# A change to a kernel

A Trainium2 kernel in raw Bass. Each change is traced through the code before it is run; then its result is given, and at the end why.

## The inputs

From the reference program:

~~~python
D_MODEL = 2048
BATCH = 1
SEQ = 256
DEPTH = 1
DEC_BATCH = 8
DEC_SEQ = 4
PAST_LEN = 2048
PAGE_SIZE = 128
MIX_WIDTH = D_MODEL
A_WIDTH = MIX_WIDTH // 2
A_GROUPS = 8
A_GROUP_DIM = A_WIDTH // A_GROUPS
A_CHUNK = 128
B_HEADS = 8
B_KEY_DIM = (MIX_WIDTH - A_WIDTH) // B_HEADS
B_VAL_DIM = B_KEY_DIM
B_WIDTH = B_HEADS * B_VAL_DIM
CONV_W = 4
CONV_DIM = 2 * B_HEADS * B_KEY_DIM + B_WIDTH
DN_CHUNK = 64
IN_DIM = 2 * A_WIDTH + CONV_DIM + B_WIDTH + 2 * B_HEADS
N_GROUPS = 4
EXPERTS_PER_GROUP = 8
N_EXPERTS = N_GROUPS * EXPERTS_PER_GROUP
TOP_K = 2
D_EXPERT = D_MODEL // 4
MOE_BLOCK = 128
PLE_DIM = 256
EPS = 1e-6
kernel_name = "hymba_chunkmlp_gdn_hmoe_ple_step"
~~~

The reference program's inputs, by name, type and shape:

~~~text
x_prompt: float32 [1, 256, 2048]
x_sample: float32 [8, 4, 2048]
state_conv: float32 [1, 8, 3, 3072]
state_delta: float32 [1, 8, 8, 128, 128]
p_prompt: float32 [1, 1, 256, 256]
p_sample: float32 [1, 8, 4, 256]
g_mix: float32 [1, 2048]
w_in: float32 [1, 2048, 6160]
w_s: float32 [1, 8, 128, 128]
b_s: float32 [1, 8, 128]
g_v: float32 [1, 8, 128]
conv_w: float32 [1, 4, 3072]
a_log: float32 [1, 8]
dt_bias: float32 [1, 8]
g_out: float32 [1, 128]
w_out: float32 [1, 2048, 2048]
g_ffn: float32 [1, 2048]
w_group: float32 [1, 2048, 4]
b_group: float32 [1, 4]
w_router: float32 [1, 2048, 32]
b_router: float32 [1, 32]
w_gate: float32 [1, 32, 2048, 512]
w_up: float32 [1, 32, 2048, 512]
w_down: float32 [1, 32, 512, 2048]
g_ple: float32 [1, 2048]
w_ple_gate: float32 [1, 2048, 2048]
w_ple: float32 [1, 256, 2048]
g_final: float32 [2048]
~~~

## The kernel

This version passes the check below. Parts that the changes do not touch are left out, as marked.

~~~python
from contextlib import ExitStack
import numpy as np
import concourse.bass as bass
from concourse import mybir
F32 = mybir.dt.float32
I32 = mybir.dt.int32
ALU = mybir.AluOpType
ACT = mybir.ActivationFunctionType
AX = mybir.AxisListType.X
P = 128
D_MODEL = 2048
KT = D_MODEL // P
PROMPT = 256
SEQS, SEQ_LEN = 8, 4
SAMPLE = SEQS * SEQ_LEN
TOK = PROMPT + SAMPLE
TILES = ((0, 128), (128, 128), (256, SAMPLE))
HEADS = 8
WIDTH = 1024
# ... lines 20 to 23 left out
RAW = PAD + PROMPT + SEQS * SROW
S_AT = PAD + PROMPT
LEVELS = 7
EXPERTS, GROUPS, PER_GROUP = 32, 4, 8
D_EXP = 512
CAP = 64
PAIRS = EXPERTS // 2
MAX_ROUNDS = -(-TOK // CAP)
PLE = 256
EPS = 1e-6
SLOTS, SLOT = 12, 2048
PIECES = 6
Q, K, V, VA, U, Z = range(PIECES)
MOE_SLOT = 16 % SLOTS
RING_BASE = [(HEADS if s < PIECES else 0) + (2 if s < MOE_SLOT else 1) for s in range(SLOTS)]
TAIL_SLOTS = SLOTS - 2
# ... lines 40 to 45 stand in the diff
    row, col = a[:, None], a[None, :]
    same = (row // SEQ_LEN) == (col // SEQ_LEN)
    parts = [("ident", row == col), ("triu", row <= col), ("before", row < col), ("ones", row >= 0 * col),
             ("causal", row >= col), ("strict", row > col),
             ("low0", (row % 2 == 1) & (col == row - 1))]
    for lev in range(LEVELS):
        b = 1 << lev
        parts.append((f"mt{lev}", (col // b % 2 == 1) & (row // b == col // b - 1)))
    parts += [("iota", np.broadcast_to(np.arange(CAP)[None, :], (P, CAP))),
              ("iota99", np.broadcast_to(99 + np.arange(EXPERTS)[None, :], (P, EXPERTS))),
# ... lines 56 to 62 stand in the diff
        at += m.shape[1]
    return np.concatenate([m.astype(np.float32) for _, m in parts], axis=1)
N_CONST = _constants().shape[1]
AHEAD = 4
FILL = [15, 9, 12, 9] + [3, 2] * 5 + [2, 2] + [4, 4, 4, 4, 3]
# ... lines 68 to 71 left out
def tail_slot(c):
    return (MOE_SLOT + c % TAIL_SLOTS) % SLOTS
# ... lines 74 to 81 left out
def trunk(nc, d, o):
    ctx = ExitStack()
    with ctx:
        def sb(name, shape, dt=F32):
            return ctx.enter_context(nc.sbuf_tensor(name, shape, dt))
        def sem(name):
            return ctx.enter_context(nc.semaphore(name))
        def sems(*names):
            return {n: sem(n) for n in names}
# ... lines 91 to 93 left out
        hn = hb[:, :].rearrange("p (t d) -> p t d", t=3)
# ... lines 95 to 97 left out
        ps = ctx.enter_context(nc.psum_tensor("ps", [P, 8, 512], F32))
        def C(name, rows=P, cols=None):
            at, n = CONSTS[name]
            return cst[0:rows, at:at + (cols or n)]
        def slot(s):
            return ring[:, s * SLOT:(s + 1) * SLOT]
# ... lines 104 to 117 left out
        gT = sb("gT", [P, 3, KT])
        gJ = sb("gJ", [P, KT])
# ... lines 120 to 135 left out
        pre = sb("pre", [P, 8, 3, 8])
        ab = sb("ab", [P, 3, 16])
        more = sb("more", [P, 1152])
# ... lines 139 to 206 left out
        lnm, lns, lnr, lnq = (sb(n, [P, 3]) for n in ("lnm", "lns", "lnr", "lnq"))
        zero = sb("zero", [P, 1])
        eps = sb("eps", [P, 1])
        flat = mixT[:, :, :].rearrange("p k n -> p (k n)")
        wd = Carve((flat[:, D_MODEL:], KT * TOK - D_MODEL))
        lgT = more[0:GROUPS + EXPERTS, 3 * PLE:3 * PLE + TOK]
        lg = wd(3, GROUPS + EXPERTS)
        rt = wd(9, 3, EXPERTS)
        rc = wd(12, 3)
        asg = sb("asg", [P, 3, EXPERTS])
        rankm = sb("rankm", [P, 3, EXPERTS + 2])
        wt = sb("wt", [P, 3, EXPERTS + 2])
# ... lines 219 to 224 stand in the diff
        hx = we(2, 4, CAP)
        xT = we(KT, P)
        gu = we(2, D_EXP)
        sg = we(2, 4, CAP)
        Pm = we(3, 2 * CAP)
        WP = we(3, 2 * CAP)
        wpT = sb("wpT", [P, TOK])
        wf = Carve((flat, KT * TOK))
        sig = wf(4, 512)
        pin = more[:, 0:3 * PLE].rearrange("p (t n) -> p t n", t=3)
# ... lines 235 to 241 left out
        ring_in = [sem(f"ring_in{s}") for s in range(SLOTS)]
        ld = sems("ld_const", "ld_x0", "ld_x1", "ld_x2", "ld_small", "ld_route", "ld_conv")
        vec_chain, act_chain = sem("vec_chain"), sem("act_chain")
        outs = sem("outs")
        norm = sems("ss_zero", "rstd", "hnorm", "tile_T", "tile_out_v", "tile_out_a")
        dec = sems("prep_mm", "prep_v", "prep_a")
        E = sems("st_ld", "w_ld", "s0_ld", "st_T", "st_in", "vaT_T", "conv_r", "cs_r", "cs_T",
                 "cs_cp", "cs_st", "va_st", "s2_st", "sn_st", "qkv_r", "sq_r", "ss_mm", "qk_r", "tok_mm", "dd_r", "D_r",
                 "tok_cp", "A_r", "AT_mm", "QKT_r", "NT_r", "W_r", "dS_mm", "W_T", "WT_r", "Wrep", "WTs_r", "ln_d",
                 "ln_sq", "vn_r", "mixA_mm", "mixA_r", "uw_mm", "uw_cp", "WQ_r", "S1_mm", "S1_r", "SQ_mm", "wS_mm",
                 "vn1_r", "vnT_r", "vnTT", "Vm_r", "vns_r", "o_mm", "S2_r", "Sn_r", "os_p", "os_r", "osq_r", "oss_mm", "rn_r", "or_r",
                 "mixB_r")
        lev_mm, lev_cp, lev_x, lev_new = sem("lev_mm"), sem("lev_cp"), sem("lev_x"), sem("lev_new")
# ... lines 255 to 263 stand in the diff
        conv_in = d["state_conv"].rearrange("l b r n -> (l b r) n")
        s_in = d["state_delta"].rearrange("l b h k v -> (l h) k b v")
        w_out = d["w_out"].rearrange("l (k p) n -> p (l k) n", p=P)
        w_pg = d["w_ple_gate"].rearrange("l (k p) n -> p (l k) n", p=P)
# ... lines 268 to 279 left out
        block = ctx.enter_context(nc.Block())
        @block.sync
        def _(sp):
# ... lines 283 to 287 left out
            def load_piece(s, col):
                sp.dma_start(slot(s).rearrange("p (k n) -> p k n", k=KT),
                             w_in[:, :, bass.ds(col, P)]).then_inc(ring_in[s], 16)
            def load_state(cols):
                for s in range(3):
                    sp.dma_start(stt[0:SEQS * PAD, s, :], conv_in[:, bass.ds(cols[s], P)]).then_inc(E["st_ld"], 16)
# ... lines 294 to 300 left out
            def load_delta(h):
                sp.dma_start(Sold, s_in[bass.ds(h, 1)].rearrange("a k b v -> (a k) b v")).then_inc(E["s0_ld"], 16)
            for s in range(PIECES):
                load_piece(s, piece_col[s])
            sp.wait_ge(norm["tile_T"], KT)
# ... lines 306 to 311 left out
            def head(h, pieces, inputs):
                snap = (lambda v: v) if isinstance(h, int) else sp.snap
                c = [snap(h * P + s * WIDTH) for s in range(3)]
                c1 = [snap(h * P + (P + s * WIDTH)) for s in range(3)]
                h1 = snap(h + 1)
                def piece(i):
                    if i < pieces:
                        n, s = divmod(AHEAD + i, PIECES)
                        at = snap(h * PIECES + (AHEAD + i + 1))
                        col = snap(h * P + ((1 + n) * P + piece_col[s]))
# ... lines 322 to 326 left out
                sp.wait_ge(norm["tile_T"], KT)
                sp.wait_ge(E["cs_cp"], h1)
                for s in range(3):
                    sp.dma_start(cv_p[:, bass.ds(c[s], P)], csT[0:PAD, s, :]).then_inc(E["cs_st"], 16)
                    sp.dma_start(cv_s[:, bass.ds(c[s], P)], csT[PAD:PAD + SEQS * PAD, s, :]).then_inc(E["cs_st"], 16)
# ... lines 332 to 334 left out
                sp.dma_start(va_s[:, bass.ds(c[0], P)], vn[0:SAMPLE, 2, :]).then_inc(E["va_st"], 16)
# ... lines 336 to 341 left out
                sp.dma_start(sd_p[bass.ds(h, 1)].rearrange("a k v -> (a k) v"), S2).then_inc(E["s2_st"], 16)
                piece(4)
                sp.wait_ge(E["Sn_r"], h1)
                sp.dma_start(sd_s[bass.ds(h, 1)].rearrange("a k b v -> (a k) b v"), Snew).then_inc(E["sn_st"], 16)
# ... lines 346 to 352 left out
            for c in range(16):
# ... lines 354 to 363 left out
                else:
                    sp.wait_ge(G["out_used"], c - SLOTS + 1)
                sp.dma_start(slot(s).rearrange("p (k n) -> p k n", k=2),
                             w_out[:, 2 * kk:2 * kk + 2, half * 1024:(half + 1) * 1024]).then_inc(ring_in[s], 16)
            def expert_of(c):
                return c // 8 if c < 16 else (c - 16) % 2
            def expert_chunk(c, e):
                r = c % 8 if c < 16 else (c - 16) // 2
                if c < 16:
                    src = (w_gate, w_up)[r % 2][bass.ds(e, 1), r // 2]
                else:
                    src = w_down[bass.ds(e, 1), r]
                s = (MOE_SLOT + c) % SLOTS
                sp.dma_start(slot(s), src.rearrange("a p n -> (a p) n")).then_inc(ring_in[s], 16)
            def gate_chunk(c):
                half, kk = divmod(c, 8)
                sp.dma_start(slot(tail_slot(c)).rearrange("p (k n) -> p k n", k=2),
                             w_pg[:, 2 * kk:2 * kk + 2, half * 1024:(half + 1) * 1024]).then_inc(ring_in[tail_slot(c)], 16)
# ... lines 382 to 387 stand in the diff
                with sp.Fori(0, PAIRS - 1) as it:
                    for c in range(24):
                        e = sp.snap(it * 2 + ((0 if c < 12 else 2) + expert_of((c + 12) % 24)))
                        first_down = 16 - 12
                        if c != first_down + 1:
                            k = sp.snap(r * (24 * PAIRS) + it * 24 + (c + (2 if c == first_down else 1)))
                            sp.wait_ge(M["used"], k)
                        expert_chunk((c + 12) % 24, e)
                for c in range(SLOTS):
                    k = sp.snap(r * (24 * PAIRS) + (24 * (PAIRS - 1) + c + 1))
                    sp.wait_ge(M["used"], k)
                    expert_chunk(c + 12, EXPERTS - 2 + expert_of(c + 12))
                k = [sp.snap(r * (24 * PAIRS) + (24 * (PAIRS - 1) + 12 + c + 1)) for c in range(SLOTS)]
                with sp.If(sp.snap(r + 1) < rounds):
                    for c in range(SLOTS):
                        sp.wait_ge(M["used"], k[c])
                        expert_chunk(c, expert_of(c))
                with sp.Else():
                    for c in range(TAIL_SLOTS):
                        sp.wait_ge(M["used"], k[c])
                        gate_chunk(c)
                    sp.wait_ge(M["used"], k[SLOTS - 1])
# ... lines 410 to 414 left out
            sp.dma_start(gfin[:, :], d["g_final"].rearrange("(a n) -> a n", a=1).to_broadcast([P, D_MODEL])).then_inc(F["gf_in"], 16)
            sp.wait_ge(F["y_r"], 1)
            sp.dma_start(y_p[:, 0, :], y[0]).then_inc(outs, 16)
            sp.wait_ge(F["y1_r"], 1)
            sp.dma_start(y_p[:, 1, :], y[1]).then_inc(outs, 16)
# ... lines 420 to 425 stand in the diff
                return pe.matmul(out, lhsT, rhs, start=start, stop=stop)
            def tr(out, in_, n):
                return pe.transpose(out, in_, C("ident", n, n))
            def tile_transposes(ph, src, ks, banks):
                for k in ks:
                    if k >= len(banks):
                        at = k - len(banks)
                        pe.wait_ge(norm["tile_out_a" if at % 2 else "tile_out_v"], 8 * ph + at // 2 + 1)
                    for t, (off, n) in enumerate(TILES):
                        last = tr(ps[:, banks[k % len(banks)], off:off + n], src[0:n, t, k * P:(k + 1) * P], n)
                    last.then_inc(norm["tile_T"], 1)
            def transposed(ph):
                pe.wait_ge(norm["tile_out_v"], 8 * (ph + 1))
                pe.wait_ge(norm["tile_out_a"], 8 * (ph + 1))
            pe.wait_ge(ld["ld_const"], 16)
            pe.wait_ge(ld["ld_conv"], 16 * 4)
            tr(ps[:, 7, 0:96], cwr[:, :], 96)
            tr(ps[:, 7, 96:96 + 3 * KT], grow[:, :], 3 * KT).then_inc(dec["prep_mm"], 1)
            pe.wait_ge(dec["prep_v"], 1)
            pe.wait_ge(norm["hnorm"], 3)
            tile_transposes(0, hn, range(KT), range(8))
            transposed(0)
            class Projection:
                def __init__(self, pieces):
                    self.at, self.pieces = 0, pieces
                def go(self, n):
                    for _ in range(min(n, KT * len(self.pieces) - self.at)):
                        i, k = divmod(self.at, KT)
                        self.at += 1
                        s, landed, emptied = self.pieces[i]
                        if k == 0:
                            pe.wait_ge(ring_in[s], landed)
# ... lines 458 to 477 left out
            def head(h, fill):
# ... lines 479 to 517 left out
                mm(ps[:, 2, PROMPT:TOK], gcol[0:SAMPLE, 2, :], C("btriu", SAMPLE)).then_inc(E["tok_mm"], 1)
# ... lines 519 to 569 left out
                mm(ps[:, 6, PROMPT:TOK], kbg[0:SAMPLE, 2, :], XTs[0:SAMPLE, :]).then_inc(E["uw_mm"], 1)
# ... lines 571 to 584 left out
                pe.transpose(ps[0:SAMPLE, 5, 0:P], vnTs, C("ident")).then_inc(E["vnTT"], 1)
# ... lines 586 to 591 left out
                mm(ps[:, 4, PROMPT:TOK], vns[0:SAMPLE, :], QKTs[0:SAMPLE, :]).then_inc(E["o_mm"], 1)
# ... lines 593 to 608 left out
            def dense(src, in_sem, in_value, used, slot_of, half, between=None):
                for kk in range(8):
# ... lines 611 to 627 left out
                    last.then_inc(used, 1)
                    if between:
                        between(kk)
            def routed(k):
                if k == 0:
                    pe.wait_ge(G["smp_add"], 1)
# ... lines 634 to 637 left out
                if k:
                    pe.wait_ge(norm["tile_out_v" if k % 2 else "tile_out_a"], 8 + (k - 1) // 2 + 1)
                    return mm(ps[0:GROUPS + EXPERTS, 7, 0:TOK], wr[:, k - 1, :], hT[:, k - 1, :], k == 1, k == KT)
            for half in range(2):
                if half:
                    pe.wait_ge(G["out_add"], 1)
                    pe.wait_ge(G["smp_cp"], 1)
# ... lines 645 to 647 left out
            pe.wait_ge(G["out_add"], 2)
            pe.wait_ge(G["smp_add"], 2)
            for k in range(KT // 2, KT + 1):
                last = routed(k)
            last.then_inc(R["lgT_mm"], 1)
            pe.wait_ge(R["lgT_r"], 1)
            for t, (off, n) in enumerate(TILES):
                last = tr(ps[0:n, 0, t * 36:(t + 1) * 36], lgT[:, off:off + n], GROUPS + EXPERTS)
            last.then_inc(R["route_mm"], 1)
            pe.wait_ge(R["asg_r"], 1)
# ... lines 658 to 660 left out
            mm(ps[:, 1, 32:64], C("before"), a1, False, True)
            mm(ps[0:SAMPLE, 1, 64:96], C("ones", P, SAMPLE), a0, True, False)
            mm(ps[0:SAMPLE, 1, 64:96], C("ones", P, SAMPLE), a1, False, False)
            mm(ps[0:SAMPLE, 1, 64:96], C("before", SAMPLE, SAMPLE), a2, False, True)
# ... lines 665 to 764 stand in the diff
            pe.wait_ge(F["p_in"], 32)
            for t, (off, n) in enumerate(TILES):
                for k in range(2):
                    last = tr(ps[:, 5 + k, off:off + n], pin[0:n, t, k * P:(k + 1) * P], n)
            last.then_inc(F["pT_T"], 1)
            def embedding(half, kk):
# ... lines 771 to 776 left out
                c0 = half * 1024 + n * 512
                for t, (off, m) in enumerate(TILES):
# ... lines 779 to 792 left out
        def _(act):
            def f(out, in_, func=ACT.Copy, **kw):
                return act.activation(out, in_, func, **kw)
# ... lines 796 to 816 left out
            def tiles_out(ph, k0=0, k1=KT, banks=range(8)):
                for k in range(k0 + 1, k1, 2):
                    act.wait_ge(norm["tile_T"], KT * ph + k + 1)
                    f(hT[:, k, :], ps[:, banks[k % len(banks)], 0:TOK], scale=gT[:, ph, k:k + 1]).then_inc(norm["tile_out_a"], 1)
            act.wait_ge(norm["ss_zero"], 1)
# ... lines 822 to 834 left out
            def piece_out(s, this, before):
                bank = ps[:, s % 2, :]
# ... lines 837 to 971 left out
            for half in range(2):
                act.wait_ge(G["out_used"], 8 * (half + 1))
                if half:
                    act.wait_ge(G["smp_add"], 1)
                sample_copies(G["smp_cp"])
                if not half:
                    act.wait_ge(G["out_add"], 1)
                    act.wait_ge(G["smp_add"], 1)
# ... lines 980 to 985 left out
            act.wait_ge(G["out_add"], 2)
            act.wait_ge(G["smp_add"], 2)
            act.wait_ge(G["smp_cp"], 2)
# ... lines 989 to 993 left out
            act.wait_ge(R["lgT_mm"], 1)
            f(lgT, ps[0:GROUPS + EXPERTS, 7, 0:TOK]).then_inc(R["lgT_r"], 1)
            ac.wait()
            for t in range(3):
                last = f(rs2[:, t:t + 1], ss[:, t:t + 1], ACT.Ln, scale=1.0 / D_MODEL, bias=ln_b[:, t:t + 1])
            ac(last)
            ac.wait()
            f(rs2[:, :], rs2[:, :], ACT.Exp, scale=-0.5).then_inc(norm["rstd"], 1)
            act.wait_ge(norm["rstd"], 2)
            for t, (_, n) in enumerate(TILES):
                f(hn[0:n, t, :], x[0:n, t, :], scale=rs2[0:n, t:t + 1]).then_inc(norm["hnorm"], 1)
            act.wait_ge(R["route_in"], 1)
            f(rt[:, 1, :, 0:4], rt[:, 0, :, 0:4], ACT.Exp).then_inc(R["route_exp"], 1)
            act.wait_ge(R["route_in"], 2)
# ... lines 1008 to 1045 stand in the diff
            for k in range(2):
                last = f(pT[:, k, :], ps[:, 5 + k, 0:TOK])
            last.then_inc(F["pT_r"], 1)
            rms()
            act.wait_ge(norm["rstd"], 3)
            def gates(t):
                f(sig[:, 2 * t:2 * t + 2, :], ps[:, 2 * t:2 * t + 2, :], ACT.Sigmoid, scale=rs2[:, t:t + 1]).then_inc(F["sg_r"], 1)
            for half in range(2):
# ... lines 1054 to 1060 left out
                f(smp[0:SAMPLE, 0:2, :], smp[0:SAMPLE, 0:2, :], ACT.Sigmoid, scale=rs2[0:SAMPLE, 2:3]).then_inc(F["ssg_r"], 1)
            rms(lambda t: squares[t], lambda t: act.wait_ge(F["x_new"], 3 + t + 1))
            act.wait_ge(norm["rstd"], 4)
            act.wait_ge(F["xg_r"], 2)
            f(y[1], y[1], scale=rs2[:, 1:2]).then_inc(F["y1_r"], 1)
        @block.vector
        def _(v):
            ch = Chain(v, vec_chain)
            ts, tt, st, cp = v.tensor_scalar, v.tensor_tensor, v.scalar_tensor_tensor, v.tensor_copy
# ... lines 1070 to 1073 left out
            def normalised_rows():
                for t, (_, n) in enumerate(TILES):
                    ts(hn[0:n, t, :], x[0:n, t, :], rs2[0:n, t:t + 1], None, ALU.mult).then_inc(norm["hnorm"], 1)
            def tiles_out(ph, k0=0, k1=KT, banks=range(8)):
                for k in range(k0, k1, 2):
                    v.wait_ge(norm["tile_T"], KT * ph + k + 1)
                    ts(hT[:, k, :], ps[:, banks[k % len(banks)], 0:TOK], gT[:, ph, k:k + 1], None, ALU.mult).then_inc(norm["tile_out_v"], 1)
            v.memset(eps[:, :], EPS)
            v.memset(lnr[:, :], 1.0)
            v.memset(ss_a[:, :], 1.0)
            v.memset(ss[:, :], 1.0).then_inc(norm["ss_zero"], 1)
            v.memset(lnm[:, :], 0.0)
# ... lines 1086 to 1093 stand in the diff
            cp(gT[:, :, :], ps[:, 7, 96:144].rearrange("p (a k) -> p a k", a=3)).then_inc(dec["prep_v"], 1)
            v.wait_ge(dec["prep_v"], 1)
            for t in range(3):
                v.wait_ge(ld[f"ld_x{t}"], 16)
            v.wait_ge(norm["rstd"], 1)
# ... lines 1099 to 1102 left out
            cp(ab[:, 0:2, :], ps[:, 2, 0:32].rearrange("p (t c) -> p t c", t=2))
            ch(cp(ab[0:SAMPLE, 2, :], ps[0:SAMPLE, 2, 32:48]))
            ch.wait()
            for t in range(3):
                last = tt(pre[:, 1, t, :], ab[:, t, 0:HEADS], dtb[:, :], ALU.add)
            ch(last)
            ch.wait()
            st(out=pre[:, 2], in0=pre[:, 1], scalar=-1.0, in1=pre[:, 1], op0=ALU.mult, op1=ALU.max).then_inc(dec["prep_v"], 1)
# ... lines 1111 to 1129 left out
            tt(pre[0:SAMPLE, 7, 2], pre[0:SAMPLE, 6, 2], pre[0:SAMPLE, 5, 2], ALU.subtract).then_inc(dec["prep_v"], 1)
# ... lines 1131 to 1138 left out
            def head(h, loop):
# ... lines 1140 to 1155 left out
                cp(cs[:, :, PAD:].rearrange("p s (b c) -> p s b c", c=PAD), raw_s[:, :, :, SEQ_LEN:]).then_inc(E["cs_r"], 1)
# ... lines 1157 to 1294 left out
            for half in range(2):
                c0 = half * 1024
                v.wait_ge(G["out_used"], 8 * (half + 1))
                for t in range(2):
                    for n in range(2):
                        xs = x[:, t, c0 + n * 512:c0 + (n + 1) * 512]
                        last = tt(xs, xs, ps[:, 2 * t + n, :], ALU.add)
                last.then_inc(G["out_add"], 1)
                v.wait_ge(G["smp_cp"], half + 1)
                xs = x[0:SAMPLE, 2, c0:c0 + 1024].rearrange("p (n c) -> p n c", n=2)
                ch(tt(xs, xs, smp[0:SAMPLE, 0:2, :], ALU.add))
                ch.wait()
                tt(xs, xs, smp[0:SAMPLE, 2:4, :], ALU.add).then_inc(G["smp_add"], 1)
                if not half:
                    tiles_out(1, 0, KT // 2, D_BANKS)
            v.wait_ge(G["out_add"], 2)
            v.wait_ge(G["smp_add"], 2)
# ... lines 1312 to 1317 left out
            v.wait_ge(norm["rstd"], 2)
            v.wait_ge(R["route_mm"], 1)
# ... lines 1320 to 1338 left out
            tt(rt[:, 0, :, 0:4], gl, c3(rc[:, 0, :], GROUPS), ALU.subtract).then_inc(R["route_in"], 1)
# ... lines 1340 to 1354 left out
            tt(rc[:, 4, :], rc[:, 6, :], rc[:, 3, :], ALU.subtract).then_inc(R["route_in"], 1)
            tt(asg[:, :, :], rt[:, 7], rt[:, 8], ALU.add).then_inc(R["asg_r"], 1)
            v.wait_ge(R["route_exp"], 1)
            seq(lambda: v.tensor_reduce(rc[:, 7, :], rt[:, 1, :, 0:4], AX, ALU.add),
                lambda: v.reciprocal(rc[:, 2, :], rc[:, 7, :]))
            v.wait_ge(R["route_exp"], 2)
# ... lines 1361 to 1367 left out
            v.wait_ge(R["asg_r"], 1)
            v.wait_ge(R["route_mm"], 2)
# ... lines 1370 to 1375 left out
            for q in range(1, MAX_ROUNDS):
                last = ts(rnd[:, q:q + 1], cnt[:, :], float(CAP * q), None, ALU.is_gt)
# ... lines 1378 to 1380 left out
            seq(lambda: v.tensor_reduce(cnt[:, :], rnd[:, :], AX, ALU.add))
            cp(rnd_i[:, :], cnt[:, :]).then_inc(R["rounds_r"], 1)
            v.wait_ge(R["rounds_r"], 1)
            rounds = v.value_load(rnd_i[0:1, 0:1], min_val=1, max_val=MAX_ROUNDS)
            def one_hots(e0):
                for t, (_, n) in enumerate(TILES):
                    for ex in range(2):
                        last = ts(Pm[0:n, t, ex * CAP:(ex + 1) * CAP], C("iota", n), rankm[0:n, t, bass.ds(e0 + ex, 1)],
                                  None, ALU.is_equal)
                last.then_inc(M["P_r"], 1)
            def weighted(e0):
                for t, (_, n) in enumerate(TILES):
                    for ex in range(2):
# ... lines 1394 to 1453 stand in the diff
            for half in range(2):
                c0 = half * 1024
                for n in range(2):
                    for t, (_, m) in enumerate(TILES):
                        v.wait_ge(F["pp_mm"], half * 6 + n * 3 + t + 1)
                        cp(tmp[0:m, t, n * 512:(n + 1) * 512], ps[0:m, 5 + t, :]).then_inc(F["pp_r"], 1)
                v.wait_ge(F["pp_r"], 6 * (half + 1))
                for t, (_, m) in enumerate(TILES):
                    if t == 1:
                        v.wait_ge(F["sigs_r"], half + 1)
                        tt(smp[0:SAMPLE, 0:2, :], smp[0:SAMPLE, 0:2, :], smp[0:SAMPLE, 2:4, :], ALU.add).then_inc(F["ssum"], 1)
                    if t < 2:
                        v.wait_ge(F["sg_r"], 2 * half + t + 1)
                        gate = sig[:, 2 * t:2 * t + 2, :]
                    else:
                        v.wait_ge(F["ssg_r"], half + 1)
                        gate = smp[0:SAMPLE, 0:2, :]
# ... lines 1471 to 1473 left out
                    xs = x[0:m, t, c0:c0 + 1024]
                    tt(xs, xs, tmp[0:m, t, :], ALU.add).then_inc(F["x_new"], 1)
# ... lines 1476 to 1480 left out
            v.wait_ge(norm["rstd"], 4)
            for t in (0, 2):
                n = TILES[t][1]
                ts(y[t][0:n, :], y[t][0:n, :], rs2[0:n, t:t + 1], None, ALU.mult).then_inc(F["y_r"], 1)
# ... lines 1485 to 1504 left out
~~~

## The check

Each version is built for the chip and then run in the instruction-level simulator with its race detector on. The run must end, and the outputs must be finite and agree with the reference within bounds. A version can fail by a data race, a semaphore race, a deadlock, NaN or inf, wrong values, a read of memory that it has not written, or a refusal by the build. The simulator fills memory that was never written with NaN and refuses most reads of bytes that still belong to an earlier tile.

## Change 1, to the kernel above

~~~diff
--- before.py
+++ after.py
@@ -40,6 +40,7 @@
 V_CHAIN, A_CHAIN = 19, 4
 D_BANKS = (5, 6)
 FAR = 1e6
+NO_ROW = 4096.0
 CONSTS = {}
 def _constants():
     a = np.arange(P)
@@ -56,7 +57,9 @@
               ("rep", row == a[None, :SAMPLE] % SEQ_LEN),
               ("seq", row // SEQ_LEN == np.arange(SEQS)[None, :]),
               ("btriu", (same & (row <= col))[:, :SAMPLE]), ("ball", same[:, :SAMPLE]),
-              ("bcausal", (same & (row >= col))[:, :SAMPLE]), ("bstrict", (same & (row > col))[:, :SAMPLE])]
+              ("bcausal", (same & (row >= col))[:, :SAMPLE]), ("bstrict", (same & (row > col))[:, :SAMPLE]),
+              ("token", row + P * np.arange(3)[None, :] - NO_ROW),
+              ("last_row", np.where(row == P - 1, TOK - 1.0, NO_ROW))]
     at = 0
     for name, m in parts:
         CONSTS[name] = (at, m.shape[1])
@@ -219,6 +222,9 @@
         cnt = sb("cnt", [P, 1])
         rnd = sb("rnd", [P, MAX_ROUNDS])
         rnd_i = sb("rnd_i", [P, 1], I32)
+        zero_p, passed = sb("zero_p", [1, 2]), sb("passed", [1, 2])
+        slot_row = sb("slot_row", [P, 1], I32)
+        h2_rows = nc.dram_tensor("h2_rows", (TOK, D_MODEL), F32).ap()
         we = Carve((flat, KT * TOK), (hT[:, :, :].rearrange("p k n -> p (k n)"), KT * TOK))
         xg = we(D_MODEL)
         yx = we(D_MODEL)
@@ -255,9 +261,8 @@
         piece_mm, piece_ev = sem("piece_mm"), sem("piece_ev")
         G = sems("out_used", "out_add", "smp_cp", "smp_add")
         R = sems("lgT_mm", "lgT_r", "route_mm", "route_in", "route_exp", "asg_r", "rounds_r")
-        M = sems("P_r", "WP_r", "wpt_T", "wpt_cp", "s0", "s1", "gT0", "gT1", "silu0", "silu1", "h0", "h1",
-                 "gathA", "gathB", "rank_r", "xgA_v", "xgB_v", "xgA_a", "xgB_a", "y_v", "y_a", "xT_T", "xT_r",
-                 "c0", "c1", "c2", "add0", "add1", "add2", "used", "moe_v")
+        M = sems("h2_st", "P_r", "WP_r", "idx_mm", "idx_r", "gath", "wpt_T", "wpt_cp", "s0", "s1", "gT0", "gT1", "silu0", "silu1",
+                 "h0", "h1", "xT_T", "xT_v", "xT_a", "y_mm", "y_v", "y_a", "c", "add", "used", "rank_r", "xg_zero", "go", "moe_v")
         F = sems("p_in", "pT_T", "pT_r", "gate_used", "sigs_r", "ssum", "sg_r", "ssg_r", "pp_mm", "pp_r", "x_new", "xg_r",
                  "y_r", "y1_r", "gf_in", "wp_in")
         w_in = d["w_in"].rearrange("l (k p) n -> p (l k) n", p=P)
@@ -382,6 +387,9 @@
             for c in range(SLOTS):
                 sp.wait_ge(G["out_used"], c + 16 - SLOTS + 1)
                 expert_chunk(c, expert_of(c))
+            for t, (off, n) in enumerate(TILES):
+                sp.wait_ge(norm["hnorm"], 3 + t + 1)
+                sp.dma_start(h2_rows[off:off + n, :], hn[0:n, t, :]).then_inc(M["h2_st"], 16)
             sp.wait_ge(R["rounds_r"], 1)
             rounds = sp.value_load(rnd_i[0:1, 0:1], min_val=1, max_val=MAX_ROUNDS)
             with sp.Fori(0, rounds) as r:
@@ -420,6 +428,33 @@
             sp.wait_ge(F["y_r"], 2)
             sp.dma_start(y_s, y[2][0:SAMPLE, :]).then_inc(outs, 16)
             sp.wait_ge(outs, 48)
+        @block.gpsimd
+        def _(pool):
+            pool.wait_ge(G["out_used"], 16)
+            pool.memset(zero_p[:, :], 0.0).then_inc(M["go"], 1)
+            pool.memset(xg, 0.0).then_inc(M["xg_zero"], 1)
+            pool.wait_ge(M["xg_zero"], 1)
+            pool.wait_ge(M["h2_st"], 16 * 3)
+            pool.wait_ge(R["rounds_r"], 1)
+            rounds = pool.value_load(rnd_i[0:1, 0:1], min_val=1, max_val=MAX_ROUNDS)
+            def gather():
+                pool.indirect_dma_start(xg, None, h2_rows, bass.IndirectOffsetOnAxis(ap=slot_row[:, 0:1], axis=0),
+                                        bounds_check=TOK - 1, oob_is_err=False).then_inc(M["gath"], 16)
+            with pool.Fori(0, rounds) as r:
+                first = pool.snap(r * PAIRS + 1)
+                pool.wait_ge(M["go"], first)
+                pool.wait_ge(M["idx_r"], first)
+                pool.tensor_tensor(passed[:, :], zero_p[:, :], zero_p[:, :], ALU.add).then_inc(M["go"], 1)
+                gather()
+                with pool.Fori(0, PAIRS - 1) as it:
+                    n1 = pool.snap(r * PAIRS + it + 1)
+                    n2 = pool.snap(n1 + 1)
+                    transposed = pool.snap(n1 * 4)
+                    pool.wait_ge(M["go"], n2)
+                    pool.wait_ge(M["xT_T"], transposed)
+                    pool.wait_ge(M["idx_r"], n2)
+                    pool.tensor_tensor(passed[:, :], zero_p[:, :], zero_p[:, :], ALU.add).then_inc(M["go"], 1)
+                    gather()
         @block.tensor
         def _(pe):
             def mm(out, lhsT, rhs, start=True, stop=True):
@@ -665,100 +700,102 @@
             mm(ps[:, 1, 96:128], C("ones"), a0, True, False)
             mm(ps[:, 1, 96:128], C("ones"), a1, False, False)
             mm(ps[:, 1, 96:128], C("ones", SAMPLE), a2, False, True).then_inc(R["route_mm"], 1)
-            pe.wait_ge(norm["hnorm"], 6)
             pe.wait_ge(R["rounds_r"], 1)
             rounds = pe.value_load(rnd_i[0:1, 0:1], min_val=1, max_val=MAX_ROUNDS)
-            def gather(nn, banks):
-                for n in nn:
-                    for t, (off, m) in enumerate(TILES):
-                        last = mm(ps[:, banks[n], :], Pm[0:m, t, :], hn[0:m, t, n * 512:(n + 1) * 512], t == 0, t == 2)
-                return last
-            def expert_inputs(v_a, v_v):
-                pe.wait_ge(M["xgB_v"], v_v)
-                pe.wait_ge(M["xgB_a"], v_a)
-                for j in range(4):
+            def slot_rows():
+                for t, (_, m) in enumerate(TILES):
+                    last = mm(ps[:, 6, 0:1], Pm[0:m, t, :], C("token", m)[:, t:t + 1], t == 0, t == 2)
+                last.then_inc(M["idx_mm"], 1)
+            def expert_inputs(js):
+                for j in js:
                     xv = xg[:, j * 512:(j + 1) * 512].rearrange("s (q i) -> s i q", i=4)
                     for i in range(4):
-                        last = tr(ps[:, 4 + j, i * P:(i + 1) * P], xv[:, i, :], P)
-                last.then_inc(M["xT_T"], 1)
-            BANK = (0, 1, 6, 7)
+                        last = tr(ps[:, j, i * P:(i + 1) * P], xv[:, i, :], P)
+                    last.then_inc(M["xT_T"], 1)
+            def gate_transposes(ex, bank):
+                for i in range(4):
+                    last = tr(ps[:, bank, i * P:(i + 1) * P], gu[:, ex, :].rearrange("s (q i) -> s i q", i=4)[:, i, :], P)
+                last.then_inc(M[f"gT{ex}"], 1)
+            def pair(r, it, more):
+                snap = pe.snap
+                n0 = snap(r * PAIRS + it)
+                n1, n2 = snap(n0 + 1), snap(n0 + 2)
+                in1, in2 = snap((n0 * 2 + 1) * 16), snap((n0 * 2 + 2) * 16)
+                moe_v = {(b, q): snap((in1, in2)[q] + b) for b in sorted({16 * v for v in RING_BASE}) for q in range(2)}
+                def landed(c):
+                    s = (MOE_SLOT + c) % SLOTS
+                    return ring_in[s], moe_v[16 * RING_BASE[s], c // SLOTS]
+                def gate_up(ex, j):
+                    for u in range(2):
+                        pe.wait_ge(*landed(8 * ex + 2 * j + u))
+                    for i in range(4):
+                        k = 4 * j + i
+                        for u in range(2):
+                            s = (MOE_SLOT + 8 * ex + 2 * j + u) % SLOTS
+                            last = mm(ps[64 * u:64 * u + 64, 4 + ex, :], xT[:, k, ex * CAP:(ex + 1) * CAP],
+                                      slot(s)[:, i * 512:(i + 1) * 512], k == 0, k == KT - 1)
+                            if i == 3:
+                                last.then_inc(M["used"], 1)
+                for j in range(4):
+                    pe.wait_ge(M["xT_a" if j % 2 else "xT_v"], snap(n0 * 2 + (j // 2 + 1)))
+                    gate_up(0, j)
+                    if j == 2:
+                        pe.wait_ge(M["add"], snap(n0 * 9 + 1))
+                        if more:
+                            pe.wait_ge(M["P_r"], n2)
+                            slot_rows()
+                        pe.wait_ge(M["WP_r"], n1)
+                        for t, (off, m) in enumerate(TILES):
+                            last = pe.transpose(ps[:, 7, off:off + m], WP[0:m, t, :], C("ident", m, m))
+                        last.then_inc(M["wpt_T"], 1)
+                for j in range(4):
+                    gate_up(1, j)
+                    if j == 0:
+                        pe.wait_ge(M["s0"], n1)
+                        if more:
+                            pe.wait_ge(M["idx_r"], n2)
+                        gate_transposes(0, 6)
+                if more:
+                    pe.wait_ge(M["gath"], snap(n2 * 16))
+                    expert_inputs((0, 1))
+                pe.wait_ge(M["s1"], n1)
+                pe.wait_ge(M["wpt_cp"], n1)
+                gate_transposes(1, 7)
+                if more:
+                    expert_inputs((2, 3))
+                pe.wait_ge(M["h0"], n1)
+                pe.wait_ge(M["h1"], n1)
+                for i in range(4):
+                    for ex in range(2):
+                        pe.wait_ge(*landed(16 + 2 * i + ex))
+                    for n in range(4):
+                        if more and i == 0:
+                            pe.wait_ge(M["xT_a" if n % 2 else "xT_v"], snap(n1 * 2 + (n // 2 + 1)))
+                        for ex in range(2):
+                            s = (MOE_SLOT + 16 + 2 * i + ex) % SLOTS
+                            last = mm(ps[64 * ex:64 * ex + 64, n, :], hx[:, ex, i, :], slot(s)[:, n * 512:(n + 1) * 512],
+                                      i == 0, i == 3)
+                            if n == 3:
+                                last.then_inc(M["used"], 1)
+                        if i == 3 and n < 3:
+                            last.then_inc(M["y_mm"], 1)
+                for n in range(4):
+                    pe.wait_ge(M["y_v" if n % 2 else "y_a"], snap(n0 * 2 + (n // 2 + 1)))
+                    for t, (off, m) in enumerate(TILES[:2]):
+                        mm(ps[:, ((4, 5), (6, 7), (0, 1), (2, 3))[n][t], :], wpT[:, off:off + m],
+                           yx[:, n * 512:(n + 1) * 512]).then_inc(M["c"], 1)
+                pe.wait_ge(M["add"], snap(n0 * 9 + 3))
+                for n in range(4):
+                    last = mm(ps[32 * n:32 * n + 32, 5, :], wpT[:, PROMPT:TOK], yx[:, n * 512:(n + 1) * 512])
+                last.then_inc(M["c"], 1)
             with pe.Fori(0, rounds) as r:
-                q1 = pe.snap(r * (PAIRS + 1) + 1)
-                n0 = pe.snap(r * PAIRS)
-                pe.wait_ge(M["add2"], pe.snap(n0 + 1))
-                pe.wait_ge(M["P_r"], q1)
-                gather((0, 1), BANK).then_inc(M["gathA"], 1)
-                gather((2, 3), BANK).then_inc(M["gathB"], 1)
-                expert_inputs(q1, q1)
-                with pe.Fori(0, PAIRS) as it:
-                    n0 = pe.snap(r * PAIRS + it)
-                    n1 = pe.snap(n0 + 1)
-                    q1 = pe.snap(r * (PAIRS + 1) + it + 1)
-                    q2 = pe.snap(q1 + 1)
-                    in1 = pe.snap((n0 * 2 + 1) * 16)
-                    in2 = pe.snap((n0 * 2 + 2) * 16)
-                    def landed(c):
-                        s = (MOE_SLOT + c) % SLOTS
-                        b = RING_BASE[s] * 16
-                        return ring_in[s], (moe_v[b, c // SLOTS])
-                    moe_v = {(b, q): pe.snap((in1, in2)[q] + b) for b in sorted({16 * v for v in RING_BASE}) for q in range(2)}
-                    pe.wait_ge(M["WP_r"], q1)
-                    pe.wait_ge(M["add2"], n1)
-                    for t, (off, m) in enumerate(TILES):
-                        last = pe.transpose(ps[:, 2, off:off + m], WP[0:m, t, :], C("ident", m, m))
-                    last.then_inc(M["wpt_T"], 1)
-                    pe.wait_ge(M["xT_r"], q1)
-                    for ex in range(2):
-                        for j in range(4):
-                            for u in range(2):
-                                sm, v = landed(8 * ex + 2 * j + u)
-                                pe.wait_ge(sm, v)
-                            for i in range(4):
-                                k = 4 * j + i
-                                for u in range(2):
-                                    s = (MOE_SLOT + 8 * ex + 2 * j + u) % SLOTS
-                                    last = mm(ps[64 * u:64 * u + 64, 4 + ex, :], xT[:, k, ex * CAP:(ex + 1) * CAP],
-                                              slot(s)[:, i * 512:(i + 1) * 512], k == 0, k == KT - 1)
-                                    if i == 3:
-                                        last.then_inc(M["used"], 1)
-                    pe.wait_ge(M["s0"], n1)
-                    pe.wait_ge(M["wpt_cp"], n1)
-                    for i in range(4):
-                        last = tr(ps[:, 2, i * P:(i + 1) * P], gu[:, 0, :].rearrange("s (q i) -> s i q", i=4)[:, i, :], P)
-                    last.then_inc(M["gT0"], 1)
-                    pe.wait_ge(M["P_r"], q2)
-                    gather((0, 1), BANK).then_inc(M["gathA"], 1)
-                    pe.wait_ge(M["s1"], n1)
-                    for i in range(4):
-                        last = tr(ps[:, 3, i * P:(i + 1) * P], gu[:, 1, :].rearrange("s (q i) -> s i q", i=4)[:, i, :], P)
-                    last.then_inc(M["gT1"], 1)
-                    gather((2, 3), BANK).then_inc(M["gathB"], 1)
-                    pe.wait_ge(M["xgA_v"], q2)
-                    pe.wait_ge(M["xgA_a"], q2)
-                    pe.wait_ge(M["h0"], n1)
-                    pe.wait_ge(M["h1"], n1)
-                    for i in range(4):
-                        for ex in range(2):
-                            sm, v = landed(16 + 2 * i + ex)
-                            pe.wait_ge(sm, v)
-                        for n in range(4):
-                            for ex in range(2):
-                                s = (MOE_SLOT + 16 + 2 * i + ex) % SLOTS
-                                last = mm(ps[64 * ex:64 * ex + 64, n, :], hx[:, ex, i, :], slot(s)[:, n * 512:(n + 1) * 512],
-                                          i == 0, i == 3)
-                                if n == 3:
-                                    last.then_inc(M["used"], 1)
-                    expert_inputs(q2, q2)
-                    pe.wait_ge(M["y_v"], n1)
-                    pe.wait_ge(M["y_a"], n1)
-                    for t, (off, m) in enumerate(TILES):
-                        if t == 1:
-                            pe.wait_ge(M["xT_r"], q2)
-                        if t == 2:
-                            pe.wait_ge(M["add0"], n1)
-                        for n in range(4):
-                            last = mm(ps[0:m, (t % 2) * 4 + n, :], wpT[:, off:off + m], yx[:, n * 512:(n + 1) * 512])
-                        last.then_inc(M[f"c{t}"], 1)
+                pe.wait_ge(M["P_r"], pe.snap(r * PAIRS + 1))
+                slot_rows()
+                pe.wait_ge(M["gath"], pe.snap((r * PAIRS + 1) * 16))
+                expert_inputs(range(4))
+                with pe.Fori(0, PAIRS - 1) as it:
+                    pair(r, it, True)
+                pair(r, PAIRS - 1, False)
             pe.wait_ge(M["moe_v"], 1)
             tile_transposes(2, x, range(KT), range(8))
             transposed(2)
@@ -1008,38 +1045,42 @@
             f(rc[:, 5, :], rc[:, 4, :], ACT.Exp).then_inc(R["route_exp"], 1)
             act.wait_ge(R["rounds_r"], 1)
             rounds = act.value_load(rnd_i[0:1, 0:1], min_val=1, max_val=MAX_ROUNDS)
-            def rows_out(j, bank):
-                return f(xg[:, j * 512:(j + 1) * 512], ps[:, bank, :])
+            def input_out(j, value):
+                act.wait_ge(M["xT_T"], value)
+                for i in range(4):
+                    k = 4 * j + i
+                    last = f(xT[:, k, :], ps[:, j, i * P:(i + 1) * P], scale=gJ[:, k:k + 1])
+                last.then_inc(M["xT_a"], 1)
+            def pair(r, it, more):
+                snap = act.snap
+                n0 = snap(r * PAIRS + it)
+                n1, n2 = snap(n0 + 1), snap(n0 + 2)
+                act.wait_ge(M["wpt_T"], n2)
+                f(wpT[:, :], ps[:, 7, 0:TOK]).then_inc(M["wpt_cp"], 1)
+                act.wait_ge(M["used"], snap(n0 * 24 + 8))
+                f(gu[:, 0, :], ps[:, 4, :]).then_inc(M["s0"], 1)
+                act.wait_ge(M["gT0"], n1)
+                f(sg[:, 0], ps[:, 6, :].rearrange("p (i s) -> p i s", i=4)[:, :, 0:CAP], ACT.Silu).then_inc(M["silu0"], 1)
+                act.wait_ge(M["used"], snap(n0 * 24 + 16))
+                f(gu[:, 1, :], ps[:, 5, :]).then_inc(M["s1"], 1)
+                if more:
+                    input_out(1, snap(n1 * 4 + 2))
+                act.wait_ge(M["gT1"], n1)
+                f(sg[:, 1], ps[:, 7, :].rearrange("p (i s) -> p i s", i=4)[:, :, 0:CAP], ACT.Silu).then_inc(M["silu1"], 1)
+                if more:
+                    input_out(3, snap(n1 * 4 + 4))
+                act.wait_ge(M["y_mm"], snap(n0 * 3 + 1))
+                f(yx[:, 0:512], ps[:, 0, :]).then_inc(M["y_a"], 1)
+                act.wait_ge(M["y_mm"], snap(n0 * 3 + 3))
+                f(yx[:, 1024:1536], ps[:, 2, :]).then_inc(M["y_a"], 1)
+            act.preload_act_table_set("silu_and_others")
             with act.Fori(0, rounds) as r:
-                q1 = act.snap(r * (PAIRS + 1) + 1)
-                act.wait_ge(M["gathA"], q1)
-                rows_out(1, 1).then_inc(M["xgA_a"], 1)
-                act.wait_ge(M["gathB"], q1)
-                rows_out(3, 7).then_inc(M["xgB_a"], 1)
-                with act.Fori(0, PAIRS) as it:
-                    n1 = act.snap(r * PAIRS + it + 1)
-                    q2 = act.snap(r * (PAIRS + 1) + it + 2)
-                    u0 = act.snap((r * PAIRS + it) * 24 + 8)
-                    u1 = act.snap(u0 + 8)
-                    u2 = act.snap(u0 + 16)
-                    act.wait_ge(M["wpt_T"], n1)
-                    f(wpT[:, :], ps[:, 2, 0:TOK]).then_inc(M["wpt_cp"], 1)
-                    act.wait_ge(M["used"], u0)
-                    f(gu[:, 0, :], ps[:, 4, :]).then_inc(M["s0"], 1)
-                    act.wait_ge(M["gT0"], n1)
-                    f(sg[:, 0], ps[:, 2, :].rearrange("p (i s) -> p i s", i=4)[:, :, 0:CAP], ACT.Silu).then_inc(M["silu0"], 1)
-                    act.wait_ge(M["used"], u1)
-                    f(gu[:, 1, :], ps[:, 5, :]).then_inc(M["s1"], 1)
-                    act.wait_ge(M["gathA"], q2)
-                    rows_out(1, 1).then_inc(M["xgA_a"], 1)
-                    act.wait_ge(M["gT1"], n1)
-                    f(sg[:, 1], ps[:, 3, :].rearrange("p (i s) -> p i s", i=4)[:, :, 0:CAP], ACT.Silu).then_inc(M["silu1"], 1)
-                    act.wait_ge(M["gathB"], q2)
-                    rows_out(3, 7).then_inc(M["xgB_a"], 1)
-                    act.wait_ge(M["used"], u2)
-                    f(yx[:, 512:1024], ps[:, 1, :])
-                    f(yx[:, 1536:2048], ps[:, 3, :]).then_inc(M["y_a"], 1)
-                    act.wait_ge(M["h1"], n1)
+                first = act.snap(r * PAIRS)
+                input_out(1, act.snap(first * 4 + 2))
+                input_out(3, act.snap(first * 4 + 4))
+                with act.Fori(0, PAIRS - 1) as it:
+                    pair(r, it, True)
+                pair(r, PAIRS - 1, False)
             act.wait_ge(M["moe_v"], 1)
             tiles_out(2)
             act.wait_ge(F["pT_T"], 1)
@@ -1086,8 +1127,8 @@
             v.memset(ab[:, :, :], 0.0)
             v.memset(zero[:, :], 0.0).then_inc(E["s2_st"], 1)
             v.memset(lns[:, :], 0.0).then_inc(E["sn_st"], 1)
-            v.memset(lnq[:, :], 0.0).then_inc(M["add2"], 1)
-            v.memset(pre[:, :, :, :], 0.0)
+            v.memset(lnq[:, :], 0.0).then_inc(M["add"], 1)
+            v.memset(pre[:, :, :, :], 0.0).then_inc(M["wpt_T"], 1)
             ch(v.memset(raw[:, :, 0:PAD], 0.0))
             v.wait_ge(dec["prep_mm"], 1)
             cp(cw[:, :, :, :], ps[:, 7, 0:96].rearrange("p (w s h) -> p w s h", w=TAPS, s=3))
@@ -1394,60 +1435,65 @@
                         last = ts(WP[0:n, t, ex * CAP:(ex + 1) * CAP], C("iota", n), rankm[0:n, t, bass.ds(e0 + ex, 1)],
                                   wt[0:n, t, bass.ds(e0 + ex, 1)], ALU.is_equal, ALU.mult)
                 last.then_inc(M["WP_r"], 1)
-            def rows_out(j, bank):
-                return cp(xg[:, j * 512:(j + 1) * 512], ps[:, bank, :])
-            def xT_out():
-                for j in range(4):
-                    for i in range(4):
-                        k = 4 * j + i
-                        last = ts(xT[:, k, :], ps[:, 4 + j, i * P:(i + 1) * P], gJ[:, k:k + 1], None, ALU.mult)
-                last.then_inc(M["xT_r"], 1)
+            def slot_rows_out():
+                ts(slot_row[:, :], ps[:, 6, 0:1], NO_ROW, C("last_row"), ALU.add, ALU.min).then_inc(M["idx_r"], 1)
+            def input_out(j, value):
+                v.wait_ge(M["xT_T"], value)
+                for i in range(4):
+                    k = 4 * j + i
+                    last = ts(xT[:, k, :], ps[:, j, i * P:(i + 1) * P], gJ[:, k:k + 1], None, ALU.mult)
+                last.then_inc(M["xT_v"], 1)
+            def pair(r, it, more):
+                snap = v.snap
+                n0 = snap(r * PAIRS + it)
+                n1, n2 = snap(n0 + 1), snap(n0 + 2)
+                up = lambda bank: ps[:, bank, :].rearrange("p (i s) -> p i s", i=4)[:, :, CAP:]
+                v.wait_ge(M["wpt_T"], n1)
+                weighted(snap(it * 2))
+                if more:
+                    one_hots(snap(it * 2 + 2))
+                    v.wait_ge(M["idx_mm"], n2)
+                    v.wait_ge(M["gath"], snap(n1 * 16))
+                    slot_rows_out()
+                v.wait_ge(M["silu0"], n1)
+                tt(hx[:, 0], sg[:, 0], up(6), ALU.mult).then_inc(M["h0"], 1)
+                if more:
+                    input_out(0, snap(n1 * 4 + 1))
+                v.wait_ge(M["silu1"], n1)
+                tt(hx[:, 1], sg[:, 1], up(7), ALU.mult).then_inc(M["h1"], 1)
+                if more:
+                    input_out(2, snap(n1 * 4 + 3))
+                v.wait_ge(M["y_mm"], snap(n0 * 3 + 2))
+                cp(yx[:, 512:1024], ps[:, 1, :]).then_inc(M["y_v"], 1)
+                v.wait_ge(M["used"], snap(n0 * 24 + 24))
+                cp(yx[:, 1536:2048], ps[:, 3, :]).then_inc(M["y_v"], 1)
+                v.wait_ge(M["add"], snap(n0 * 9 + 1))
+                for n in range(4):
+                    for t in range(2):
+                        v.wait_ge(M["c"], snap(n0 * 9 + (2 * n + t + 1)))
+                        xs = x[:, t, n * 512:(n + 1) * 512]
+                        tt(xs, xs, ps[:, ((4, 5), (6, 7), (0, 1), (2, 3))[n][t], :], ALU.add).then_inc(M["add"], 1)
+                v.wait_ge(M["c"], snap(n0 * 9 + 9))
+                for n in range(4):
+                    xs = x[0:SAMPLE, 2, n * 512:(n + 1) * 512]
+                    last = tt(xs, xs, ps[32 * n:32 * n + 32, 5, :], ALU.add)
+                last.then_inc(M["add"], 1)
             with v.Fori(0, rounds) as r:
-                q1 = v.snap(r * (PAIRS + 1) + 1)
-                n0 = v.snap(r * PAIRS)
+                first = v.snap(r * PAIRS)
                 one_hots(0)
-                weighted(0)
-                v.wait_ge(M["gathA"], q1)
-                rows_out(0, 0).then_inc(M["xgA_v"], 1)
-                v.wait_ge(M["gathB"], q1)
-                rows_out(2, 6).then_inc(M["xgB_v"], 1)
-                v.wait_ge(M["xT_T"], q1)
-                xT_out()
-                with v.Fori(0, PAIRS) as it:
-                    n1 = v.snap(r * PAIRS + it + 1)
-                    q2 = v.snap(r * (PAIRS + 1) + it + 2)
-                    u2 = v.snap((r * PAIRS + it) * 24 + 24)
-                    e2 = v.snap(it * 2 + 2)
-                    one_hots(e2)
-                    v.wait_ge(M["wpt_T"], n1)
-                    weighted(e2)
-                    v.wait_ge(M["silu0"], n1)
-                    tt(hx[:, 0], sg[:, 0], ps[:, 2, :].rearrange("p (i s) -> p i s", i=4)[:, :, CAP:], ALU.mult).then_inc(M["h0"], 1)
-                    v.wait_ge(M["gathA"], q2)
-                    rows_out(0, 0).then_inc(M["xgA_v"], 1)
-                    v.wait_ge(M["silu1"], n1)
-                    tt(hx[:, 1], sg[:, 1], ps[:, 3, :].rearrange("p (i s) -> p i s", i=4)[:, :, CAP:], ALU.mult).then_inc(M["h1"], 1)
-                    v.wait_ge(M["gathB"], q2)
-                    rows_out(2, 6).then_inc(M["xgB_v"], 1)
-                    v.wait_ge(M["used"], u2)
-                    cp(yx[:, 0:512], ps[:, 0, :])
-                    cp(yx[:, 1024:1536], ps[:, 2, :]).then_inc(M["y_v"], 1)
-                    v.wait_ge(M["xT_T"], q2)
-                    xT_out()
-                    v.wait_ge(M["add2"], n1)
-                    for t, (_, n) in enumerate(TILES):
-                        v.wait_ge(M[f"c{t}"], n1)
-                        for c in range(2):
-                            xs = x[0:n, t, c * 1024:(c + 1) * 1024].rearrange("p (a b) -> p a b", a=2)
-                            b0 = (t % 2) * 4 + 2 * c
-                            last = tt(xs, xs, ps[0:n, b0:b0 + 2, :], ALU.add)
-                        last.then_inc(M[f"add{t}"], 1)
-                e_end = v.snap((r + 1) * (PAIRS + 1))
+                v.wait_ge(M["idx_mm"], v.snap(first + 1))
+                slot_rows_out()
+                input_out(0, v.snap(first * 4 + 1))
+                input_out(2, v.snap(first * 4 + 3))
+                with v.Fori(0, PAIRS - 1) as it:
+                    pair(r, it, True)
+                pair(r, PAIRS - 1, False)
+                e_end = v.snap((r + 1) * PAIRS)
                 v.wait_ge(M["P_r"], e_end)
                 v.wait_ge(M["WP_r"], e_end)
                 ts(rankm[:, :, :], rankm[:, :, :], -float(CAP), None, ALU.add).then_inc(M["rank_r"], 1)
                 v.wait_ge(M["rank_r"], v.snap(r + 1))
-                v.wait_ge(M["add2"], v.snap((r + 1) * PAIRS + 1))
+                v.wait_ge(M["add"], v.snap((r + 1) * PAIRS * 9 + 1))
             v.memset(zero[:, :], 0.0).then_inc(M["moe_v"], 1)
             tiles_out(2)
             v.wait_ge(norm["rstd"], 3)
~~~

### Trace

1. Hunks in order.
 - Constants: adds `NO_ROW`, `token` (3 columns) and `last_row` (1 column).
 - Buffers: `zero_p`, `passed`, `slot_row` (int32), and DRAM `h2_rows` [288, 2048].
 - Semaphores: the table `M` is rewritten.
 - SP: three stores of `hn` to `h2_rows`.
 - Pool: a new block with memsets, a counter `go`, and an indirect gather into `xg`.
 - PE: one-hot gather matmuls become `slot_rows` (bank 6). `pair` uses banks 0-3 (inputs, down), 4/5 (gate and up), 6/7 (transposes), then all eight for the combine.
 - ACT and DVE: evacuations are split by bank. Two early memsets seed `add` and `wpt_T`.

2. Index arithmetic. `token` holds row+128t-4096, so `slot_rows` gives token-4096 for a filled slot and 0 for an empty one. `ts(slot_row..., NO_ROW, C("last_row"), ALU.add, ALU.min)` gives token, or 4096 when empty. Partition 127 is capped at 287. All values are integers below 2^24, exact in fp32. With `bounds_check=TOK-1, oob_is_err=False` index 4096 is skipped. Does a skipped row leave NaN in `xg`? `pool.memset(xg, 0.0)` precedes the first gather with a wait on `xg_zero`; later leftovers are finite rows. WP is zero at empty slots, so they contribute zero.

3. Does the memset of `xg` hit live data? The carve puts `xg` in flat[0:2048], `yx` in 2048-4096, and `hx` in 4096-4608, which is exactly KT*TOK = 4608. The routing scratch `wd` starts at `flat[:, D_MODEL:]`, outside `xg`. The mixer data in flat is read by the out projection, and `pool.wait_ge(G["out_used"], 16)` covers 8 chunks in each of 2 halves. Whether ACT's sum-of-squares scratch lies there is in left-out lines, so nothing is concluded from it. `Pm` and `WP` lie in `hT`, whose routing reads end before `lgT_mm`.

4. `h2_rows`. ACT increments `hnorm` to 4, 5, 6 in order; SP waits 3+t+1 and stores 128, 128 and 32 rows. Three DMAs share `h2_st`, which the Trainium skill's DMA page warns about for intermediate values, but Pool waits for all 48. The stores do not depend on expert progress, so SP blocks on nothing that needs SP.

5. Pool loop. `go` starts at 1. Round 0 waits 1 and then makes it 2; inner it=0 waits n2=2; it=14 waits 16 and makes it 17. Round 1 waits 16+1=17. Each `passed` write therefore waits for the one before.
 `xT_T` is waited at n1*4: pair 0's four transposes before pair 1 overwrites `xg`. A new round's first gather has no such wait. DVE starts that round only after `add` reaches (r+1)*144+1, and `P_r`, `idx_mm` and `idx_r` carry the order to Pool. One gather is in flight at a time, so `gath` at n*16 is a full completion.

6. `slot_row` reuse. DVE waits `gath` at n1*16 before rewriting it, so the previous gather has finished. Could this deadlock? In pair 0 the value is 16, from the preamble gather, on which PE also waits. PE issues `slot_rows` at j==2 after `P_r` n2, and DVE runs `one_hots` before its `idx_mm` wait. No cycle. `Pm` is rewritten only after the earlier `idx_mm` was met.

7. Seeds. `wpt_T` is 1 from the memset. DVE waits n1, so pair 0 passes and pair 1 needs one PE transpose. ACT waits n2=2 at pair 0, which is PE's first increment. `add` starts at 1 and grows 9 per pair: 8 in the n/t loop plus one for the sample. `c` also grows 9.

8. Gate-and-up banks. Pair 1 writes bank 4 at j=0, before its `add` wait. Is bank 4 still being read? At the end of pair 0 PE waited `add` >= 0*9+3 = 3: the seed plus the two adds of banks 4 and 5. That frees bank 4. Bank 5 then takes the sample product, read by add 9; `gate_up(1)` follows the j==2 wait for 10. Banks 6 and 7 are first touched after that wait too.

9. Bank 6. `slot_rows`, then DVE's `idx_r`; `gate_transposes(0, 6)` waits `idx_r` n2. Bank 7: ACT copies `wpT`, and `gate_transposes(1, 7)` waits `wpt_cp`. ACT's silu reads end before DVE reads the same bank through `silu0`/`silu1`. PE waits `h0` and `h1` before combine n=1 uses 6/7. Combine n=0 uses 4/5 after `s0` and `s1`.

10. Banks 0-3. Transposes for pair 1 go there during pair 0, after the j==2 wait freed the previous combine. Input evacuations: DVE j=0,2 at 5 and 7, ACT j=1,3 at 6 and 8. Down products wait `xT_v`/`xT_a` at n1*2+1 or +2 before overwriting each bank. `y_mm` rises 3 per pair: ACT takes bank 0 at 1, bank 2 at 3; DVE takes bank 1 at 2, bank 3 at `used` 24. The combine waits alternate `y_a` and `y_v`, so banks 0/1 are free at n=2 and 2/3 at n=3.

11. Cycle check for a middle pair. PE issues inputs 0 and 1, then waits `s1`, which needs only `used` +16. ACT then takes input 1 and waits `gT1`; PE provides it, then inputs 2 and 3. DVE reaches `h1` after input 0, available already. PE's wait on `h1` resolves. The last pair (`more` false) drops every wait on a next gather together with its producer. Per round `P_r` = 1+15 = 16, `WP_r` = 16, and `xT_T` = 4+60 = 64, matching the next round's bases.

12. Removed wait: ACT's `h1`. Next pair's write of `sg` waits `gT0`, which PE issues after its own earlier `h0`/`h1` waits. PE's `hnorm` 6 went with its reads of `hn`. `xT` is overwritten only after transposes queued behind `gate_up(1)`; the tensor page gives matmuls in-order completion.

13. Operands. Sample outputs at partitions 0/32/64/96 are legal column tiles. `tt(xs, xs, ps[32 * n:...])` has one SBUF and one PSUM input, so the rule about two SBUF inputs in different quadrants does not apply. Pool touches only SBUF and DRAM. `weighted(snap(it * 2))` is called with the plain integer 30 in the last pair, whereas `head` avoids `snap` on integers; whether that is refused is not shown. The Trainium skill does not say. Register use in the doubled body cannot be counted either.

14. Weighing. No printed line leaves an access unordered or a count short. The riskiest new access is the gather overwriting `xg`, closed by `pool.wait_ge(M["xT_T"], transposed)` and, across rounds, by the `add` wait. Remaining doubt lies in the integer `snap`, registers and the unseen scratch. The forecast is a pass.

Verdict before the run: it passes the check (chance of passing: 70 in 100).

### Result

The version passed the check. It also gave the right result on a Trainium2 chip.

## Why change 1 passed

A near version failed with a data race:

~~~text
RaceCondition: Single-core race (core 0)
READ(gate) without proper synchronization with prior op WRITE(gate) which is Pool instruction #8, but this READ is only synchronized with Pool instructions through #6.
Prior Instruction I-710 :  PL TensorTensor wait:S[idx_r]>=R[Pool_tmp_707] out=[dt.float32@gate_set:[[2, 1], [1, 2]]] in=[dt.float32@gate_set:[[2, 1], [1, 2]], dt.float32@gate_set:[[2, 1], [1, 2]]] op=AluOpType.add 
Current Instruction I-729 :  PL TensorTensor wait:S[idx_r]>=R[Pool_tmp_726] out=[dt.float32@gate_set:[[2, 1], [1, 2]]] in=[dt.float32@gate_set:[[2, 1], [1, 2]], dt.float32@gate_set:[[2, 1], [1, 2]]] op=AluOpType.add 
~~~

From that version to this one:

~~~diff
--- before.py
+++ after.py
@@ -223,5 +223,5 @@
         rnd = sb("rnd", [P, MAX_ROUNDS])
         rnd_i = sb("rnd_i", [P, 1], I32)
-        gate = sb("gate", [1, 2])
+        zero_p, passed = sb("zero_p", [1, 2]), sb("passed", [1, 2])
         slot_row = sb("slot_row", [P, 1], I32)
         h2_rows = nc.dram_tensor("h2_rows", (TOK, D_MODEL), F32).ap()
@@ -263,5 +263,5 @@
         R = sems("lgT_mm", "lgT_r", "route_mm", "route_in", "route_exp", "asg_r", "rounds_r")
         M = sems("h2_st", "P_r", "WP_r", "idx_mm", "idx_r", "gath", "wpt_T", "wpt_cp", "s0", "s1", "gT0", "gT1", "silu0", "silu1",
-                 "h0", "h1", "xT_T", "xT_v", "xT_a", "y_mm", "y_v", "y_a", "c", "add", "used", "rank_r", "xg_zero", "moe_v")
+                 "h0", "h1", "xT_T", "xT_v", "xT_a", "y_mm", "y_v", "y_a", "c", "add", "used", "rank_r", "xg_zero", "go", "moe_v")
         F = sems("p_in", "pT_T", "pT_r", "gate_used", "sigs_r", "ssum", "sg_r", "ssg_r", "pp_mm", "pp_r", "x_new", "xg_r",
                  "y_r", "y1_r", "gf_in", "wp_in")
@@ -432,5 +432,5 @@
         def _(pool):
             pool.wait_ge(G["out_used"], 16)
-            pool.memset(gate[:, :], 0.0)
+            pool.memset(zero_p[:, :], 0.0).then_inc(M["go"], 1)
             pool.memset(xg, 0.0).then_inc(M["xg_zero"], 1)
             pool.wait_ge(M["xg_zero"], 1)
@@ -443,6 +443,7 @@
             with pool.Fori(0, rounds) as r:
                 first = pool.snap(r * PAIRS + 1)
+                pool.wait_ge(M["go"], first)
                 pool.wait_ge(M["idx_r"], first)
-                pool.tensor_tensor(gate[:, :], gate[:, :], gate[:, :], ALU.add)
+                pool.tensor_tensor(passed[:, :], zero_p[:, :], zero_p[:, :], ALU.add).then_inc(M["go"], 1)
                 gather()
                 with pool.Fori(0, PAIRS - 1) as it:
@@ -450,7 +451,8 @@
                     n2 = pool.snap(n1 + 1)
                     transposed = pool.snap(n1 * 4)
+                    pool.wait_ge(M["go"], n2)
                     pool.wait_ge(M["xT_T"], transposed)
                     pool.wait_ge(M["idx_r"], n2)
-                    pool.tensor_tensor(gate[:, :], gate[:, :], gate[:, :], ALU.add)
+                    pool.tensor_tensor(passed[:, :], zero_p[:, :], zero_p[:, :], ALU.add).then_inc(M["go"], 1)
                     gather()
         @block.tensor
~~~

The break in the near version was in the pool's small gate instruction, which carries the wait on `idx_r` ahead of each `gather()`. The near version ran `pool.tensor_tensor(gate[:, :], gate[:, :], gate[:, :], ALU.add)`, reading what the preceding such instruction wrote; the waits between them, on `xT_T` and `idx_r`, are not on that instruction's completion. The message names the pair: I-710 writes `gate`, I-729 reads it, and the read is synchronized only through #6 while the write is #8.

The rule, from the message, is that the checker does not accept Pool program order as ordering. The Trainium skill's GPSIMD page asks for a semaphore where a different core wrote the bytes. Both operands here have the same start and one partition, so the page does not establish harm on a chip for this pair; that was not run.

The passing code reads only `zero_p`, written once by the memset that raises `go` to 1. Each add writes `passed` and increments `go`, and the next waits for it: 1 at the first outer trip, then `n2` = 2 to 16 in the inner loop, leaving 17, which is what round 1's `first` requires. That orders the `zero_p` read after the memset and every `passed` write after the one before it.

The trace in hindsight. The forecast was right. Step 5 decided it: it counted `go` through 1, 2, 16 and 17 and closed the repeated `passed` writes. It left the read of `zero_p` after its memset implicit, and step 14 named the `xg` overwrite as riskiest instead of the Pool-to-Pool pair. The recounts hold: 16 for `P_r` per round, 64 for `xT_T`, 9 `add` increments per pair, 4608 columns in the carve. Step 3 left the unseen scratch open, and step 13 left the integer `snap(it * 2)` and register use open; the pass shows that the build accepts the last two and that the checker found no race over the scratch.

To carry over. When a small Pool instruction is added in a loop to carry a wait, check its own operands: a read or rewrite of what the preceding Pool instruction wrote needs a semaphore wait or an explicit drain for this race detector, and the count of such a wait must carry across rounds.
